# A change to a kernel

A Trainium2 kernel in raw Bass. Each change is traced through the code before it is run; then its result is given, and at the end why.

## The inputs

From the reference program:

~~~python
D_MODEL = 1024
BATCH = 1
SEQ = 1024
DEPTH = 1
DEC_BATCH = 8
DEC_SEQ = 8
PAST_LEN = 4096
PAGE_SIZE = 128
MLA_HEADS = 8
NOPE_DIM = 64
ROPE_DIM = 32
V_DIM = 64
Q_LORA = 384
KV_LORA = 256
MLA_WIDTH = MLA_HEADS * V_DIM
MLA_SCALE = (NOPE_DIM + ROPE_DIM) ** -0.5
ROPE_THETA = 10000.0
Q_BLOCK = 128
CONV_DIM = D_MODEL // 2
CONV_WIDTH = 3
MEM_LEN = 256
X_HEADS = 4
X_HEAD_DIM = 128
X_WIDTH = X_HEADS * X_HEAD_DIM
X_SCALE = X_HEAD_DIM ** -0.5
N_BRANCH = 3
NORM_EPS = 1e-6
DEEPNORM_ALPHA = (2 * DEPTH) ** 0.25
DEEPNORM_BETA = (8 * DEPTH) ** -0.25
NEG_INF = -1e30
SPLIT_SIZES = (Q_LORA, KV_LORA, ROPE_DIM, MLA_WIDTH,
               CONV_DIM, CONV_DIM, CONV_DIM, CONV_DIM,
               X_WIDTH, X_WIDTH, N_BRANCH * D_MODEL)
IN_COLS = int(sum(SPLIT_SIZES))
SPLIT_POINTS = tuple(int(v) for v in np.cumsum(SPLIT_SIZES)[:-1])
kernel_name = "hybrid_mla_shortconv_memxattn_step"
~~~

The reference program's inputs, by name, type and shape:

~~~text
x_prompt: float32 [1, 1024, 1024]
x_sample: float32 [8, 8, 1024]
mem_prompt: float32 [1, 256, 1024]
cache_ckv: float32 [1, 320, 128, 256]
cache_kr: float32 [1, 320, 128, 32]
cache_conv: float32 [1, 8, 2, 512]
cache_mem_k: float32 [1, 8, 256, 4, 128]
cache_mem_v: float32 [1, 8, 256, 4, 128]
page_table: int32 [8, 32]
w_in: float32 [1, 1024, 7328]
q_norm_g: float32 [1, 384]
kv_norm_g: float32 [1, 256]
w_uq: float32 [1, 384, 768]
w_uk: float32 [1, 256, 8, 64]
w_uv: float32 [1, 256, 8, 64]
conv_w: float32 [1, 3, 512]
w_mk: float32 [1, 1024, 512]
w_mv: float32 [1, 1024, 512]
w_p_mla: float32 [1, 512, 1024]
w_p_conv: float32 [1, 512, 1024]
w_p_x: float32 [1, 512, 1024]
w_o: float32 [1, 1024, 1024]
ln_g: float32 [1, 1024]
ln_b: float32 [1, 1024]
~~~

## The kernel

This version passes the check below. Parts that the changes do not touch are left out, as marked.

~~~python
from contextlib import ExitStack
import numpy as np
import concourse.bass as bass
from concourse import mybir
F32 = mybir.dt.float32
F32R = mybir.dt.float32r
I32 = mybir.dt.int32
ALU = mybir.AluOpType
ACT = mybir.ActivationFunctionType
AX = mybir.AxisListType.X
P = 128
BANK = 512
# ... lines 13 to 15 left out
SEQ, DECB, DECS, MEM = 1024, 8, 8, 256
CONV_W = 3
NS = DECB * DECS
T = SEQ + NS
NPT = SEQ // P
NT = NPT + 1
PAST, PAGE = 4096, 128
NPAGES = PAST // PAGE
H, NOPE, ROPE, VD = 8, 64, 32, 64
QK = NOPE + ROPE
HALF = ROPE // 2
QL, KVL = 384, 256
QT, CT = QL // P, KVL // P
MLAW, CONVD, XH, XD = H * VD, D // 2, 4, 128
XW = XH * XD
LAT = QL + KVL + ROPE
# ... lines 32 to 35 left out
NEG = -1e30
# ... lines 37 to 51 left out
def rows(i):
    return P if i < NPT else NS
# ... lines 54 to 58 left out
    def __call__(self, name, shape, dt=F32):
# ... lines 60 to 65 left out
def project_latents(nc, ps, a, k, at):
# ... lines 67 to 76 left out
    k["uq"], k["ukv"] = m("p2_uq", [P, QT, H * QK]), m("p2_kv", [P, 2, CT, H * VD])
# ... lines 78 to 86 left out
    assert w_at + 4 * (2 * QT * H * QK + 4 * CT * H * VD) <= w_at + 8 * KT * LAT
    m = Map(nc, w_at)
    k["uqh"], k["uql"] = m("p2_uqh", [P, QT, H * QK], F32R), m("p2_uql", [P, QT, H * QK], F32R)
    k["kvh"], k["kvl"] = m("p2_kvh", [P, 2, CT, H * VD], F32R), m("p2_kvl", [P, 2, CT, H * VD], F32R)
# ... lines 91 to 96 left out
    krt, krs = m("p2_krt", [P, NT, ROPE]), m("p2_krs", [P, NT, ROPE])
    k["kr"] = m("p2_kr", [P, NT, ROPE])
# ... lines 99 to 108 left out
    def t_place(n):
        return (n % (NGR // 2)) // 2, n // (NGR // 2), slice(n % 2 * GW, (n % 2 + 1) * GW)
    w_in = a["w_in"][0]
    with ExitStack() as c:
        sem = lambda n: k["sem"]("p1_" + n)
# ... lines 114 to 130 left out
        def _(sp):
# ... lines 132 to 140 left out
            def t_store(n):
                z, _ = t_set(n)
                kt, pp, cols = t_place(n)
                cols = slice(pp * PW + cols.start, pp * PW + cols.stop)
# ... lines 145 to 202 left out
        def _(pe):
# ... lines 204 to 218 left out
            def latents(i, chunks):
                r, b = rows(i), 4 + 2 * (i % 2)
                tok = slice(i * P, i * P + r)
# ... lines 222 to 258 left out
            for h in range(XH):
                for n, (t0, tn) in enumerate(PIECES):
# ... lines 261 to 263 left out
                    wc = slice(h * P, (h + 1) * P)
# ... lines 265 to 324 left out
        def _(dve):
            dve.memset(blank[:, :], 0.0).then_inc(blanked, 1)
            dve.memset(k["ssq"][NS:P, NT - 1, :], 1.0).then_inc(zeroed, 2)
# ... lines 328 to 331 left out
            def x_lo(i):
# ... lines 333 to 335 left out
                tok = slice(i * P, i * P + r)
                dve.tensor_tensor(xl[:, :, tok], src[:, :, 0:r], f32(xh[:, :, tok]), ALU.subtract).then_inc(xl_done, 1)
            def make(n):
# ... lines 339 to 348 left out
                dve.tensor_tensor(f[:, :, :].rearrange("p (k h) w -> p k h w", k=2), by_block(xh), by_block(xl), ALU.add
# ... lines 350 to 374 left out
            for j, n in ((0, QL), (1, KVL)):
                last = dve.tensor_scalar(ms[:, :, j:j + 1], k["ssq"][:, :, j:j + 1], 1.0 / n, EPS, ALU.mult, ALU.add)
# ... lines 377 to 403 left out
            for tt, r in ((slice(0, NPT), P), (slice(NPT, NT), NS)):
                dve.tensor_tensor(krt[0:r, tt], raw[0:r, tt], k["cos"][0:r, tt], ALU.mult)
                dve.tensor_tensor(krs[0:r, tt, 0:HALF], raw[0:r, tt, HALF:ROPE], k["sin"][0:r, tt, 0:HALF], ALU.mult)
                dve.tensor_tensor(krs[0:r, tt, HALF:ROPE], raw[0:r, tt, 0:HALF], k["sin"][0:r, tt, HALF:ROPE],
                                  ALU.mult).then_inc(kr_step, 1)
            dve.wait_ge(kr_step, 2)
            dve.tensor_tensor(kr[:, 0:NPT], krt[:, 0:NPT], krs[:, 0:NPT], ALU.add)
            dve.tensor_tensor(kr[0:NS, NPT], krt[0:NS, NPT], krs[0:NS, NPT], ALU.add)
            make(NGR // 2 + 6)
            dve.wait_ge(normed, NT)
            dve.tensor_copy(k["cn"][:, :], tok[0:NS, NPT, QL:QL + KVL])
            make(NGR // 2 + 7)
        @block.gpsimd
        def _(pool):
            for u in range(NW):
                hi, lo, t = halves(u)
                pool.wait_ge(wh_done, u + 1)
                mine = slice(0, CUT if u < KT else XW)
# ... lines 422 to 428 left out
def key_ends(k, u):
    cols = slice(u // 4 * BANK, (u // 4 + 1) * BANK)
# ... lines 431 to 434 left out
def keys_product(pe, ps, k, u):
    tokens = slice(u // 4 * BANK, (u // 4 + 1) * BANK)
    pair = slice(u % 4 * P, (u % 4 + 1) * P)
    for t in range(CT):
        for n, (w, x) in enumerate(((k["kvh"], k["gh"]), (k["kvl"], k["gh"]), (k["kvh"], k["gl"]))):
            last = pe.matmul(ps[:, key_bank(u), :], w[:, 0, t, pair], x[:, t, tokens],
                             start=(t == 0 and n == 0), stop=(t == CT - 1 and n == 2))
# ... lines 442 to 445 left out
def make_qkv(nc, ps, a, k, at, block):
    uqh, uql, kvh, kvl, kr, tok = k["uqh"], k["uql"], k["kvh"], k["kvl"], k["kr"], k["tok"]
    assert at <= k["qkv_at"] - 4 * (2 * QT * H * QK + 4 * CT * H * VD)
    ch = Map(nc, at)("p2_ch", [P, 2, QT, P], F32R)
    m = Map(nc, k["qkv_low"])
    t1, t2 = m("p2_t1", [P, H, ROPE]), m("p2_t2", [P, H, ROPE])
    cl = m("p2_cl", [P, 2, QT, P], F32R)
    assert m.at <= k["high"]
    gh, gl = k["gh"], Map(nc, k["qkv_at"])("p2_gl", [P, CT, SEQ], F32R)
    k["gl"] = gl
    m = Map(nc, k["qkv_at"] + 2 * 4 * 2 * (QT + CT) * P)
    qh, ql = m("p3_qh", [QK, 2, SEQ], F32R), m("p3_ql", [QK, 2, SEQ], F32R)
    kh, kl = m("p3_kh", [QK, 2, SEQ], F32R), m("p3_kl", [QK, 2, SEQ], F32R)
    k["split"] = qh, ql, kh, kl
    k["split_at"] = k["qkv_at"] + 2 * 4 * 2 * (QT + CT) * P
# ... lines 461 to 463 left out
    with ExitStack() as c:
        sem = lambda n: k["sem"]("p2_" + n)
# ... lines 466 to 474 left out
        def head_ends(n):
            part = HEAD_PARTS[n]
            cols = slice((part % 2) * BANK, (part % 2 + 1) * BANK)
            bank = (2, 3, 0, 1)[n]
            if part < 2:
                return ps[0:QK, bank, :], [qh[:, 0, cols]], [ql[:, 0, cols]]
            return (ps[0:ROPE, bank, :], [kh[NOPE:QK, s, cols] for s in range(2)],
                    [kl[NOPE:QK, s, cols] for s in range(2)])
        @block.sync
        def _(sp):
            sp.dma_start(a["new_ckv_p"][0, 0].rearrange("(t p) c -> p t c", p=P),
                         tok[:, 0:NPT, QL:QL + KVL]).then_inc(out, 16)
            sp.dma_start(a["new_ckv_s"][0].rearrange("b s c -> (b s) c"),
                         tok[0:NS, NPT, QL:QL + KVL]).then_inc(out, 16)
            sp.dma_start(a["new_kr_p"][0, 0].rearrange("(t p) c -> p t c", p=P), kr[:, 0:NPT, :]).then_inc(out, 16)
            sp.dma_start(a["new_kr_s"][0].rearrange("b s c -> (b s) c"), kr[0:NS, NPT, :]).then_inc(out, 16)
            sp.wait_ge(out, 64)
        @block.tensor
        def _(pe):
            def turn(p):
# ... lines 495 to 499 left out
                for t in range(QT + CT):
# ... lines 501 to 503 left out
                if i == NPT:
                    last = pe.transpose(ps[0:ROPE, 2 * s + 1, CT * P:CT * P + r], kr[0:r, i, :], k["ident"][0:r, 0:r])
                last.then_inc(turned, 1)
            def queries(p):
# ... lines 508 to 512 left out
                for half in range(2):
                    cols = slice(half * 4 * QK, (half + 1) * 4 * QK)
# ... lines 515 to 519 left out
            def values(p):
                if p > 1:
                    pe.wait_ge(v_kept, p - 1)
                tokens = slice((p - 1) * P, p * P)
                for t in range(CT):
                    for n, (x, w) in enumerate(((gh, kvh), (gh, kvl), (gl, kvh))):
                        last = pe.matmul(ps[:, 7, :], x[:, t, tokens], w[:, 1, t, :],
                                         start=(t == 0 and n == 0), stop=(t == CT - 1 and n == 2))
# ... lines 528 to 561 left out
        def _(act):
            def hi(p):
# ... lines 564 to 569 left out
                c1 = ps[:, 2 * s + 1, 0:CT * P].rearrange("p (t w) -> p t w", w=P)
# ... lines 571 to 573 left out
                else:
                    nc.scalar.activation(k["cnT"][:, :, :], c1[:, :, 0:r], ACT.Copy)
                    last = nc.scalar.activation(k["krT"][:, :], ps[0:ROPE, 2 * s + 1, CT * P:CT * P + r], ACT.Copy)
                last.then_inc(ch_done, 1)
            def keep_q(p):
# ... lines 579 to 581 left out
                for half in range(2):
                    cols = slice(half * 4 * QK, (half + 1) * 4 * QK)
# ... lines 584 to 618 left out
        def _(dve):
            def lo(p):
# ... lines 621 to 625 left out
                c1 = ps[:, 2 * s + 1, 0:CT * P].rearrange("p (t w) -> p t w", w=P)
                last = dve.tensor_tensor(cl[:, s, :, 0:r], c0[:, :, 0:r], f32(ch[:, s, :, 0:r]), ALU.subtract)
                if p:
                    tokens = slice((p - 1) * P, p * P)
                    last = dve.tensor_tensor(gl[:, :, tokens], c1, f32(gh[:, :, tokens]), ALU.subtract)
                last.then_inc(cl_done, 1)
            def rope(p):
# ... lines 633 to 638 left out
                cos = k["cos"][0:r, i, :].unsqueeze(1).broadcast_to([r, H, ROPE])
                sin = k["sin"][0:r, i, :].unsqueeze(1).broadcast_to([r, H, ROPE])
                dve.tensor_tensor(t1[0:r], qr, cos, ALU.mult)
                dve.tensor_tensor(t2[0:r, :, 0:HALF], qr[:, :, HALF:ROPE], sin[:, :, 0:HALF], ALU.mult)
                dve.tensor_tensor(t2[0:r, :, HALF:ROPE], qr[:, :, 0:HALF], sin[:, :, HALF:ROPE], ALU.mult).then_inc(q_rope, 1)
                dve.wait_ge(q_rope, 2 * p + 1)
                dve.tensor_tensor(qr, t1[0:r], t2[0:r], ALU.add).then_inc(q_rope, 1)
# ... lines 646 to 668 left out
def prompt_attention(nc, ps, a, k, at, block):
# ... lines 670 to 673 left out
    qh, ql, kh, kl = k["split"]
    PR, PT, LAG = 8, 4, 3
# ... lines 676 to 681 left out
    blocks = [(h, j) for h in range(H) for j in BLOCKS]
    NB = len(blocks)
    units = [(h, 2 * j + e) for h, j in blocks for e in range(2)]
    NU = len(units)
    n_chunks = lambda n: units[n][1] // 4 + 1
    def turns(g):
        h = g // 4 + 1
        return [("turn", h, part) for part in ((1,), (2, 3), (0,), ())[g % 4]] if g < NB and h < H else []
# ... lines 690 to 707 left out
        both = [(2 * m, 0), (2 * m, 1), (2 * m + 1, 0), (2 * m + 1, 1)]
        return both if m < j else [both[0], both[1], both[3]]
    with ExitStack() as c:
        sem = lambda n: k["sem"]("p3_" + n)
# ... lines 712 to 723 left out
        def turn_ends(item):
            _, n, part = item
            cols = slice((part % 2) * BANK, (part % 2 + 1) * BANK)
            if part < 2:
                return ps[0:QK, 4 + place[item] % 2, :], qh[:, n % 2, cols], ql[:, n % 2, cols]
# ... lines 729 to 741 left out
        def _(pe):
# ... lines 743 to 762 left out
            def scores(n):
# ... lines 764 to 774 left out
                q = slice(i * P, (i + 1) * P)
                for ck in range(i // 4 + 1):
                    k0, kn = ck * BANK, min(BANK, (i + 1) * P - ck * BANK)
                    for j, (x, w) in enumerate(((qh, kh), (qh, kl), (ql, kh))):
# ... lines 779 to 781 left out
            def values(item):
# ... lines 783 to 786 left out
                if c == 0:
                    pe.wait_ge(k_kept, H)
# ... lines 789 to 824 left out
        def _(act):
            def high(item):
                if item[2] < 2:
                    act.wait_ge(turned, place[item] + 1)
                else:
                    act.wait_ge(k_kept, H // 2 + item[1] // 2 + 1)
# ... lines 831 to 874 left out
        def _(dve):
# ... lines 876 to 886 left out
            def row_max(n):
# ... lines 888 to 892 left out
                dve.tensor_tensor(src[:, w - P:w], src[:, w - P:w], k["causal"][:, :], ALU.add).then_inc(masked, 1)
                dve.wait_ge(masked, n + 1)
                dve.tensor_reduce(nmax[:, n % PR:n % PR + 1], src[:, 0:w], AX, ALU.max, negate=True).then_inc(maxed, 1)
# ... lines 896 to 900 left out
            def join(g):
# ... lines 902 to 909 left out
                dve.tensor_tensor(out[:, q0:QB], ps[0:VD, 6 + g % 2, q0:QB], low[:, g % 2, q0:QB],
                                  ALU.add).then_inc(y_done, 1)
# ... lines 912 to 930 left out
        def _(pool):
            for n in range(NU):
# ... lines 933 to 936 left out
G = NPAGES // 4
NG = DECB * G
S, LAG, AHEAD, NSC, IN_FLIGHT = 4, G, 6, G + 4, 4
# ... lines 940 to 942 left out
def decode_space(nc, k, at):
    e = {}
    m = Map(nc, at)
    e["qlat"], e["qrope"] = m("p5_qlat", [P, CT, DECB, H * DECS]), m("p5_qrope", [P, DECB, H * DECS])
    e["mask"] = m("p5_mask", [H * DECS, DECB, NS])
    e["rows"], e["rot_rows"] = m("p5_rows", [P, NR, 2], I32), m("p5_rot_rows", [P, NR], I32)
    e["row_in"] = m("p5_row_in", [P, 1])
    e["raw_r"] = m("p5_rawr", [P, RAWR, ROTK * ROPE])
    e["raw_r_end"] = m.at
    e["end"] = k["top"] + 4 * QT * H * QK - 4 * ROWK * NAT * KVL
    assert m.at <= e["end"]
    m = Map(nc, e["end"])
    e["raw_c"] = m("p5_rawc", [P, NAT, ROWK, KVL])
    e["raw_in"] = [k["sem"](f"p5_raw_in{j}") for j in range(NAT)]
    e["raw_r_in"] = [k["sem"](f"p5_raw_r_in{j}") for j in range(RAWR)]
# ... lines 958 to 964 stand in the diff
KEYS_EARLY = (7, 11, 15, 19, 23, 27, 32, 32)
def key_slot(n):
    return (n + S) % (2 * S)
def raw_slot(h):
    return (h + NAT - 2) % NAT
def turn_key_group(dve, e, n):
    h, part = n // 2, slice(n % 2 * 4, n % 2 * 4 + 4)
# ... lines 972 to 974 left out
def turn_rotary(dve, e, n):
# ... lines 976 to 978 left out
    return dve.transpose(e["rT"][:, x:x + 2].rearrange("p x a w -> p (x a w)"),
                         e["raw_r"][:, r % RAWR, half * ROWK * ROPE:(half + 1) * ROWK * ROPE])
# ... lines 981 to 998 left out
def cross_prompt(nc, ps, a, k, at, e, clear_old):
# ... lines 1000 to 1002 left out
    wuk, qlat, qrope = k["ukv"][:, 0], e["qlat"], e["qrope"]
# ... lines 1004 to 1008 left out
    wukT, qsT = m("p5_wukT", [NOPE, H, KVL]), m("p5_qsT", [NOPE, H, NS])
# ... lines 1010 to 1014 left out
    assert m.at <= TOP - 4 * 2 * CT * H * VD
    KV_BANK, LAT_BANK, KT_BANK = ((7, 4), (5, 6)), (1, 2), (0, 3)
    units = [(4 * b + i, h) for b in range(NPT // 4) for h in range(XH) for i in range(4)]
    NU = len(units)
    k["y_x_rest"] = (*units[NU - 4], 5 + (NU // 4 - 1) % 2)
    with ExitStack() as c:
        sem = lambda n: k["sem"]("p4_" + n)
# ... lines 1022 to 1035 left out
        def _(sp):
# ... lines 1037 to 1044 left out
            for t in range(CT):
                for z in range(4):
                    sp.dma_start(k["q_kept"][:, :, 4 * t + z, :].rearrange("b r w -> r b w"),
                                 qlat[32 * z:32 * (z + 1), t, :, :]).then_inc(q_stored, 16)
            sp.wait_ge(q_stored, 16 * 4 * CT)
# ... lines 1050 to 1057 left out
        def _(pe):
# ... lines 1059 to 1077 left out
            for h in range(H):
                last = pe.transpose(ps[0:QK, 0, h * NS:(h + 1) * NS], k["q_s"][:, h * QK:(h + 1) * QK],
                                    k["ident"][0:NS, 0:NS])
            last.then_inc(q_turned, 1)
            for t in range(CT):
                for j in range(H // 2):
# ... lines 1084 to 1089 left out
            for t in range(CT):
                for half in range(2):
                    memory(1, wv_low, [2 + 2 * t + half])
                    for h in range(4 * half, 4 * half + 4):
                        last = pe.matmul(ps[:, LAT_BANK[t], h * NS:(h + 1) * NS], wukT[:, h, t * P:(t + 1) * P],
# ... lines 1095 to 1120 left out
            def values(f):
# ... lines 1122 to 1124 left out
                pe.wait_ge(pt_done, 2 * f + 2)
                if f >= 2:
                    pe.wait_ge(y_kept, f - 1)
                for j in range(MT):
# ... lines 1129 to 1154 stand in the diff
                act.wait_ge(turned, z + 1)
                nc.scalar.activation(memTh[:, 2 * z:2 * z + 2, :], ps[:, z, :].rearrange("p (t w) -> p t w", w=MEM),
                                     ACT.Copy).then_inc(mh_done, 1)
            def w_high(kind, t):
# ... lines 1159 to 1188 left out
                act.wait_ge(o_done, f + 1)
                nc.scalar.activation(k["y_x"][:, h, i * P:i * P + BANK], ps[:, 5 + f % 2, :], ACT.Copy).then_inc(y_kept, 1)
            for n in range(NU + 6):
                if n < NU:
# ... lines 1193 to 1199 stand in the diff
            by_seq = lambda x: x.rearrange("p b (h w) -> p h b w", w=DECS)
            def mem_low(z):
                dve.wait_ge(mh_done, z + 1)
                cols = slice(2 * z, 2 * z + 2)
# ... lines 1204 to 1213 left out
            q = ps[:, 0, :].rearrange("p (h w) -> p h w", w=NS)
            dve.tensor_copy(qsT[:, :, :], q[0:NOPE])
            for j in range(4):
                last = dve.tensor_copy(by_seq(qrope[j * ROPE:(j + 1) * ROPE]),
                                       q[NOPE:QK].rearrange("p h (b w) -> p h b w", w=DECS))
            last.then_inc(q_kept, 1)
            dve.wait_ge(uk_turned, 1)
            for z in range(2):
                for t in range(CT):
# ... lines 1223 to 1229 left out
            dve.tensor_scalar(e["rot_rows"][:, :], e["rot_rows"][:, :], float(RPP), e["row_in"][:, :], ALU.mult, ALU.add
                              ).then_inc(rot_rows_done, 1)
            dve.wait_ge(rot_rows_done, 1)
            for s in range(2):
                last = dve.tensor_scalar(e["rows"][:, :, s], e["rot_rows"][:, :], 2.0, float(s), ALU.mult, ALU.add)
            last.then_inc(rows_done, 1)
            dve.wait_ge(lat_done, 1)
            for t in range(CT):
                last = dve.tensor_copy(by_seq(qlat[:, t]),
                                       ps[:, LAT_BANK[t], :].rearrange("p (h b w) -> p h b w", b=DECB, w=DECS))
# ... lines 1240 to 1244 left out
            for n in range(NU + 1):
                if n < NU:
# ... lines 1247 to 1249 left out
                    dve.tensor_reduce(nmax[:, n % PR:n % PR + 1], ps[:, n % 3, 0:MEM], AX, ALU.max,
# ... lines 1251 to 1296 left out
def late_space(nc, k, e, at, dec_at):
# ... lines 1298 to 1303 left out
    assert m.at <= at + 4 * (2 * NT * ROPE + CT * NS + NS + KVL) == dec_at
# ... lines 1305 to 1310 left out
    x_in = [k["sem"](f"p7_x_in{z}") for z in range(3)]
# ... lines 1312 to 1323 left out
def decode_attention(nc, ps, a, k, at, e, late, clear_old):
    R = H * DECS
# ... lines 1326 to 1328 left out
    qlat, qrope, mask, wuv = e["qlat"], e["qrope"], e["mask"], k["ukv"][:, 1]
    q_rows, q_in = e["q_rows"], e["q_in"]
    kT, rT = e["kT"], e["rT"]
    m = Map(nc, at + 8 * S * P * (NB + 1))
    sc, zero = m("p5_sc", [P, NSC, HK]), m("p5_zero", [P, HK])
    sn = mask
    pt = m("p5_pt", [P, 2, 2, 2, P])
    ptn = m("p5_ptn", [NS, 2, R])
    gmax, nmax, mh = m("p5_gmax", [P, DECB, G + 2]), m("p5_nmax", [P, 2]), m("p5_mh", [P, 2])
    tots, tot, rec = m("p5_tots", [P, 2, G + 1]), m("p5_tot", [P, 2]), m("p5_rec", [P, 2])
    tlow, tsum = m("p5_tlow", [R, 2]), m("p5_tsum", [R, 2])
    on, pair_id = m("p5_on", [P, KVL]), m("p5_pair_id", [P, R])
    oT = m("p5_oT", [P, CT, H, NS])
    SIDE = 4
    def bank_at(n):
        return 4 if n // S == 1 else 0
# ... lines 1345 to 1349 left out
    with ExitStack() as c:
        sem = lambda n: k["sem"]("p5_" + n)
# ... lines 1352 to 1354 left out
                                                 sem("exped"))
        tot_done, tot_shift, tot_sum, rec_low, recd = (sem("tot_done"), sem("tot_shift"), sem("tot_sum"),
                                                       sem("rec_low"), sem("recd"))
        p_turned, pt_done, pv_done = sem("p_turned"), sem("pt_done"), sem("pv_done")
# ... lines 1359 to 1366 stand in the diff
            body = flat[:, 0:(DECB - 1) * step].rearrange("p (b w) -> p b w", w=step)
            return body[:, :, 0:DECS], flat[:, (DECB - 1) * step:]
        @block.sync
        def _(sp):
            for b in range(2, DECB):
                sp.wait_ge(scored, (b - 1) * G // S)
# ... lines 1373 to 1378 left out
            for blk, part in X_EARLY:
                if mid and late["x_free"](blk, part) >= NG - LAG:
                    sp.wait_ge(scored, NG // S)
# ... lines 1382 to 1384 left out
                sp.wait_ge(pv_done, late["x_free"](blk, part))
                load_x(sp, k, late, blk, part)
        @block.tensor
        def _(pe):
            def turn_side(j):
                if j:
                    pe.wait_ge(side_kept, j)
                pe.wait_ge(exped, j * (G + 1) + 1)
                last = pe.transpose(ps[0:NS, SIDE, 0:R], sn[:, j, :], k["ident"][0:R, 0:R])
                if j == 1:
                    pe.wait_ge(cleared, 1)
                if 0 < j < DECB - 1:
                    last = turn_out(j - 1)
                last.then_inc(side_turned, 1)
            def turn_out(b):
                pe.wait_ge(o_normed, b + 1)
                for t in range(CT):
                    last = pe.matmul(ps[:, SIDE, (1 + t) * R:(2 + t) * R], on[:, t * P:(t + 1) * P], pair_id[:, :],
                                     start=True, stop=True)
                return last
            def scores(n, part):
                b = n // G
                x = key_slot(n)
                cols = lambda i, f: ps[f * R:(f + 1) * R, bank_at(n) + i, 0:S * 64].rearrange("p (x w a) -> p x a w", x=S, a=2)
                if 0 in part:
# ... lines 1410 to 1416 stand in the diff
                for d in part:
                    for f in range(2):
                        for i in range(4):
                            rows = slice(32 * i, 32 * (i + 1))
                            last = pe.matmul(cols(i, f), q_rows[rows, b % 2, d, :],
                                             kT[rows, x:x + S, 2 * f:2 * f + 2, d, :], start=(d == 0), stop=False,
                                             tile_position=(32 * i, f * R))
                if NB - 1 not in part:
                    return
                for f in range(2):
                    for i in range(4):
                        rows = slice(32 * i, 32 * (i + 1))
# ... lines 1429 to 1436 stand in the diff
                    last = pe.transpose(ps[:, probs_at(p)[0], w * P:(w + 1) * P],
                                        sc[:, (p + w // 2) % NSC, w % 2:HK:2],
                                        k["ident"][:, :])
                last.then_inc(p_turned, 1)
            def values(n):
                b, g = n // G, n % G
                pe.wait_ge(pt_done, n // 2 + 1)
                to, held = acc(b), probs_at(n - n % 2)[1]
                if g == 0:
# ... lines 1446 to 1448 left out
                    pe.matmul(ps[0:R, to, 0:KVL], ptn[:, b % 2, :], k["cn"][:, :], start=True, stop=False)
                for f in range(2):
                    for e in range(2):
                        last = pe.matmul(ps[e * R:(e + 1) * R, to, 0:KVL], held[:, n % 2, f, e * R:(e + 1) * R],
                                         raw_c[:, raw_slot(n // 2), 4 * (n % 2) + 2 * e + f, :], start=(g == 0 and f == 0 and e == 1),
                                         stop=(g == G - 1 and f == 1))
                last.then_inc(pv_done, 1)
            def pair(p):
                values(p)
                values(p + 1)
            for n in range(0, NG, S):
                p = n - LAG
                if p == 0:
                    scores(n, range(NB))
                    turn_side(0)
                    turn_probs(0)
                elif p > 0 and p % G == 0:
                    scores(n, range(NB // 2))
                    turn_side(p // G)
                    turn_probs(p)
# ... lines 1469 to 1474 stand in the diff
                    if p % G == 0:
                        turn_probs(p + 4)
                    pair(p + 2)
            turn_side(DECB - 1)
            turn_probs(NG - G)
            for p in range(NG - G, NG, 2):
# ... lines 1481 to 1483 left out
                if p == NG - G:
# ... lines 1485 to 1489 left out
            for h in range(H):
                for t in range(CT):
                    last = pe.matmul(ps[0:VD, 7, h * NS:(h + 1) * NS], wuv[:, t, h * VD:(h + 1) * VD], oT[:, t, h, :],
                                     start=(t == 0), stop=(t == CT - 1))
            last.then_inc(y_done, 1)
        def out_cols(b):
            src = ps[:, SIDE, R:(1 + CT) * R].rearrange("p (t h w) -> p t h w", h=H, w=DECS)
            return [(oT[:, t, :, b * DECS:(b + 1) * DECS], src[:, t]) for t in range(CT)]
        @block.scalar
        def _(act):
            def side(j):
                act.wait_ge(side_turned, j + 1)
                last = nc.scalar.activation(ptn[:, j % 2, :], ps[0:NS, SIDE, 0:R], ACT.Copy)
# ... lines 1503 to 1513 left out
            def exps(b, g):
# ... lines 1515 to 1517 left out
                r = R if g < 0 else P
                x = sn[:, b, :] if g < 0 else sc[:, (b * G + g) % NSC, :]
                nc.scalar.activation(x, x, ACT.Exp, bias=nmax[0:r, b % 2:b % 2 + 1],
                                     accum_out=tots[0:r, b % 2, g + 1:g + 2]).then_inc(exped, 1)
            def finish(b):
                act.wait_ge(pv_done, (b + 1) * G)
# ... lines 1524 to 1527 left out
            nc.scalar.activation(k["y_x"][:, h, i * P:i * P + BANK], ps[:, bank, :],
                                 ACT.Copy).then_inc(rest_kept, 1)
            for b in range(DECB - 1):
                p = b * G
# ... lines 1532 to 1544 left out
            for g in range(-1, G):
                exps(DECB - 1, g)
        @block.vector
        def _(dve):
            def keys(n):
                if n >= 2 * S:
                    dve.wait_ge(scored, (n - 2 * S) // S + 1)
                turn_key_group(dve, e, n)
                turn_key_group(dve, e, n + 1)
                turn_rotary(dve, e, n).then_inc(keys_done, 1)
            def keys_at(n):
# ... lines 1556 to 1561 stand in the diff
                if n >= NSC:
                    dve.wait_ge(p_turned, (n - NSC) // 2 + 1)
                by_row = lambda x: x.rearrange("p (i w) -> p i w", i=4)
                src = ps[:, bank_at(n):bank_at(n) + 4, n % S * 64:(n % S + 1) * 64]
                dve.tensor_tensor_reduce(by_row(sc[:, n % NSC, :]), src, by_row(zero[:, :]), 1.0, -3e38, ALU.add, ALU.max,
# ... lines 1567 to 1572 stand in the diff
                    dve.tensor_reduce(mh[R:P, s:s + 1], gmax[R:P, b, 0:G], AX, ALU.max).then_inc(upper, 1)
                    dve.wait_ge(upper, b + 1)
                    if b >= 2:
                        dve.wait_ge(low_max, b - 1)
                    dve.tensor_copy(gmax[0:R, b, G + 1:G + 2], mh[R:P, s:s + 1]).then_inc(shifted, 1)
                    dve.wait_ge(shifted, b + 1)
                    if b == 0:
                        dve.wait_ge(new_maxed, 1)
                    elif b >= 2:
                        dve.wait_ge(exped, (b - 1) * (G + 1))
                    dve.tensor_reduce(nmax[0:R, s:s + 1], gmax[0:R, b, :], AX, ALU.max, negate=True).then_inc(low_max, 1)
                    dve.wait_ge(low_max, b + 1)
                    dve.tensor_copy(nmax[R:P, s:s + 1], nmax[0:R, s:s + 1]).then_inc(maxed, 1)
# ... lines 1586 to 1590 left out
            def total(b):
                s = b % 2
                one = lambda x, lo, hi: x[lo:hi, s:s + 1]
                dve.wait_ge(exped, (b + 1) * (G + 1))
# ... lines 1595 to 1597 left out
                dve.tensor_reduce(tot[:, s:s + 1], tots[:, s, :], AX, ALU.add).then_inc(tot_done, 1)
                dve.wait_ge(tot_done, b + 1)
                dve.tensor_copy(one(tlow, 0, R), one(tot, R, P)).then_inc(tot_shift, 1)
                dve.wait_ge(tot_shift, b + 1)
                dve.tensor_tensor(one(tsum, 0, R), one(tot, 0, R), one(tlow, 0, R), ALU.add).then_inc(tot_sum, 1)
                dve.wait_ge(tot_sum, b + 1)
                dve.reciprocal(one(rec, 0, R), one(tsum, 0, R)).then_inc(rec_low, 1)
                dve.wait_ge(rec_low, b + 1)
                dve.tensor_copy(one(rec, R, P), one(rec, 0, R)).then_inc(recd, 1)
            def side(j):
                dve.wait_ge(side_turned, j + 1)
                dve.tensor_copy(ptn[:, j % 2, :], ps[0:NS, SIDE, 0:R]).then_inc(side_kept, 1)
            def finish(b):
                dve.wait_ge(pv_done, (b + 1) * G)
                dve.wait_ge(recd, b + 1)
                dve.tensor_scalar(on[:, :], ps[:, acc(b), 0:KVL], rec[:, b % 2:b % 2 + 1], None, ALU.mult).then_inc(o_normed, 1)
            def place_out(b):
                dve.wait_ge(o_turned, b - DECB + 3)
# ... lines 1616 to 1630 stand in the diff
            dve.memset(tots[:, :, :], 0.0).then_inc(cleared, 1)
# ... lines 1632 to 1639 stand in the diff
                for x in early_keys:
                    keys(x)
                for x in range(n, n + S):
                    keep_scores(x)
                for x in keys_at(n)[len(early_keys):]:
                    keys(x)
            side(DECB - 1)
            for p in range(NG - G, NG, 2):
                probs(p)
                if p == NG - G:
                    finish(DECB - 2)
                if p == NG - G + 2:
                    place_out(DECB - 2)
                if p == NG - G + 4:
# ... lines 1654 to 1660 left out
            for h in range(XH):
                dve.tensor_copy(q6[:, :, h, 0:DECS], k["qx_s"][:, h, :].rearrange("p (b s) -> p b s", s=DECS))
        @block.gpsimd
        def _(pool):
# ... lines 1665 to 1668 left out
            for n in range(0, NG, S):
                pool.wait_ge(scored, n // S + 1)
                fetch(n // 2 + 5)
                if n // S + RAWR + 1 < NR:
                    gather_rotary(nc, a, e, n // S + RAWR + 1)
# ... lines 1674 to 1692 left out
def merge_space(nc, k, at, late):
# ... lines 1694 to 1709 left out
    e["pd"] = [m(f"p7_pd{z}", [P, DECB, 2 + DECS]) for z in range(2)]
# ... lines 1711 to 1754 left out
def w_sum(dve, e, g, i):
    n = 2 * g
    first, second = e["sums"]
    if i == S1:
# ... lines 1759 to 1762 left out
        op = dve.tensor_tensor(first[:, :, :], raw_half(e, n, 1), raw_half(e, n + 1, 1), ALU.add)
# ... lines 1764 to 1786 left out
def cross_decode(nc, ps, a, k, at, e):
# ... lines 1788 to 1793 left out
    R = P // XH
# ... lines 1795 to 1808 left out
    with ExitStack() as c:
        sem = lambda n: k["sem"]("p6_" + n)
# ... lines 1811 to 1838 left out
        def _(pe):
# ... lines 1840 to 1849 left out
            def scores(b):
# ... lines 1851 to 1854 left out
                for h in range(XH):
                    last = pe.matmul(ps[h * R:(h + 1) * R, 4, 0:MEM], q[:, b, h, :], kT[:, b % 2, h, :], start=True,
                                     stop=True, tile_position=(0, h * R))
# ... lines 1858 to 1865 left out
            def values(b):
# ... lines 1867 to 1869 left out
                for j in range(MT):
                    for h in range(XH):
                        last = pe.matmul(ps[h * R:(h + 1) * R, 6, 0:XD], pt[:, b % 2, j, h * R:(h + 1) * R],
                                         kv(b)[:, 1, j, h * XD:(h + 1) * XD], start=(j == 0), stop=(j == MT - 1),
                                         tile_position=(0, h * R))
# ... lines 1875 to 1894 left out
        def _(act):
# ... lines 1896 to 1914 left out
            src = ps[0:VD, 7, :].rearrange("p (j z w) -> p j z w", z=2, w=NS)
# ... lines 1916 to 1928 left out
        def _(dve):
# ... lines 1930 to 1935 left out
            def maxima(b):
# ... lines 1937 to 1939 left out
                dve.tensor_reduce(nmax[:, b % 2:b % 2 + 1], ps[:, 4, 0:MEM], AX, ALU.max, negate=True
# ... lines 1941 to 1953 left out
            def keep_y(b):
                dve.wait_ge(o_turned, b + 1)
                src = ps[:, 7, 0:P].rearrange("p (h w) -> p h w", w=R)
                dve.tensor_copy(k["y_x"][:, :, SEQ + b * DECS:SEQ + (b + 1) * DECS], src[:, :, 0:DECS]).then_inc(y_kept, 1)
# ... lines 1958 to 1967 left out
def merge(nc, ps, a, k, e):
# ... lines 1969 to 1997 left out
    m_last = t("p8_m_last", [P, KT, NS])
    assert t.at <= set0[-1] + 4 * T
    w_o = Map(nc, e["wr_at"])("p8_w_o", [P, KT, D])
    two = [(slice(half * NS, (half + 1) * NS), slice(half * BANK, (half + 1) * BANK)) for half in range(2)]
# ... lines 2002 to 2012 left out
    STARTS = (A11, S1, A12)
    def banks(g, chain):
        lo = (2 * (g % 2), 4, 6)[chain]
        return slice(lo, lo + 2)
# ... lines 2017 to 2028 left out
    with ExitStack() as c:
        sem = lambda n: k["sem"]("p7_" + n)
# ... lines 2031 to 2076 left out
        def _(sp):
# ... lines 2078 to 2154 left out
            for part, half in two:
                sp.dma_start(g_two[part, :], a["ln_g"][:, half].broadcast_to([NS, BANK])).then_inc(ln_in, 16)
                sp.dma_start(b_two[part, :], a["ln_b"][:, half].broadcast_to([NS, BANK])).then_inc(ln_in, 16)
# ... lines 2158 to 2189 left out
        def _(pe):
            def product(g, i):
# ... lines 2192 to 2215 left out
                for z in range(2):
                    for t in range(KH):
                        for n, (part, v) in enumerate(((0, xh), (0, xl), (1, xh))):
                            last = pe.matmul(ps[:, lo + z, 0:PW], w[:, q % NW, part, t, :], v[:, t, z * PW:(z + 1) * PW],
                                             start=(i in STARTS and t == 0 and n == 0), stop=(t == KH - 1 and n == 2),
                                             skip_group_check=(i not in STARTS))
# ... lines 2222 to 2251 left out
            for i in range(NT):
# ... lines 2253 to 2271 left out
                for t in range(KT):
# ... lines 2273 to 2277 left out
                    mine = slice(i * P, i * P + r)
# ... lines 2279 to 2363 left out
        def _(dve):
            def add(g, o):
# ... lines 2366 to 2369 left out
                dve.tensor_tensor(dest(g, o), sums(g, chain), temp[part][:, :, :], ALU.add).then_inc(added[o], 1)
            n_silu = [0]
            n_conv = [0]
            def finish(g, o):
# ... lines 2374 to 2397 left out
                else:
# ... lines 2399 to 2403 left out
                    else:
# ... lines 2405 to 2407 left out
                        by_seq = lambda ap: ap.rearrange("p (b s) -> p b s", s=DECS)
                        last = dve.tensor_tensor(pd[tile][:, :, 2:2 + DECS], by_seq(v[:, 1, pn:PW]), by_seq(y[:, SEQ:T]),
                                                 ALU.mult)
                    last.then_inc(used, 1)
            def convolve(g, tile):
# ... lines 2413 to 2418 left out
                y_d = y[:, SEQ:T].rearrange("p (b s) -> p b s", s=DECS)
                for n in range(CONV_W):
                    tap = cw[:, n, j:j + 1]
                    for src, dst in ((x_p[:, n:n + SEQ], y[:, 0:SEQ]), (x_d[:, :, n:n + DECS], y_d)):
                        if n:
                            last = dve.scalar_tensor_tensor(out=dst, in0=src, scalar=tap, in1=dst, op0=ALU.mult, op1=ALU.add)
# ... lines 2425 to 2430 left out
                dve.tensor_copy(st[:, j, 2:2 + 2 * DECB].rearrange("p (b k) -> p b k", k=2), x_d[:, :, DECS:DECS + 2]
# ... lines 2432 to 2457 left out
            for g in range(NGRP):
# ... lines 2459 to 2474 left out
                add(g, 0)
# ... lines 2476 to 2481 left out
                add(g, 1)
# ... lines 2483 to 2489 left out
                add(g, 2)
# ... lines 2491 to 2496 left out
            for p in range(NJ):
# ... lines 2498 to 2519 left out
                if bi:
                    dve.wait_ge(freed, NP * (p + 1))
                    dst, z = mt[:, d, :], stage[:, d % 2, :]
                    if bi == 1:
                        dve.tensor_tensor(dst, dst, z, ALU.add).then_inc(summed, 1)
                    else:
                        dve.wait_ge(summed, d + 1)
                        dve.tensor_tensor(z, z, dst, ALU.add).then_inc(zed, 1)
# ... lines 2528 to 2537 left out
            for d in range(KT):
                last = dve.tensor_tensor(m_last[:, d, :], f32(mh[:, d, SEQ:T]), f32(ml[d][:, SEQ:T]), ALU.add)
# ... lines 2540 to 2543 left out
            for i in range(NT):
# ... lines 2545 to 2554 left out
                dve.scalar_tensor_tensor(out=h, in0=xr[0:r, s, 0:width], scalar=ALPHA, in1=src, op0=ALU.mult,
                                         op1=ALU.add).then_inc(h_done, 1)
# ... lines 2557 to 2561 left out
                if last_tile:
                    dve.tensor_copy(stats[0:NS, s, 1, :], stats[NS:P, s, 0, :])
                    dve.tensor_copy(stats[NS:P, s, 1, :], stats[0:NS, s, 0, :]).then_inc(shifted, 1)
# ... lines 2565 to 2567 left out
                dve.tensor_scalar(one(ve), mv[0:r, s, 1:2], EPS, None, ALU.add).then_inc(eps_in, 1)
# ... lines 2569 to 2574 left out
                dve.scalar_tensor_tensor(out=h, in0=h, scalar=one(rs), in1=b_w[0:r, :],
                                         op0=ALU.mult, op1=ALU.add).then_inc(ready, 1)
def hybrid_step(nc, a):
    with ExitStack() as c:
        ps = c.enter_context(nc.psum_tensor("ps", [P, 8, BANK], F32))
        keep = Map(nc, (nc.sbuf_base + 63) // 32 * 32)
        sems = []
        def sem(name):
            sems.append(nc.alloc_semaphore(name=name))
            return sems[-1]
# ... lines 2585 to 2595 left out
        k["q_kept"] = nc.dram_tensor("q_kept", [DECB, 32, KVL // 32, H * DECS], F32).ap()
        small = keep.at
        k |= {"ssq": keep("ssq", [P, NT, 2]), "q_s": keep("q_s", [NS, H * QK]), "qx_s": keep("qx_s", [P, XH, NS])}
# ... lines 2599 to 2601 left out
        k["y_x"], k["y_mla"] = keep("y_x", [P, XH, T]), keep("y_mla", [P, H // 2, T])
# ... lines 2603 to 2605 left out
        k["top"] = TOP - 4 * (QT * H * QK + 2 * CT * H * VD)
        attn = Map(nc, keep.at)
        k["cos"], k["sin"] = attn("cos", [P, NT, ROPE]), attn("sin", [P, NT, ROPE])
# ... lines 2609 to 2627 left out
        before = len(sems)
# ... lines 2629 to 2636 left out
def tables():
    pos = np.zeros((NT, P), np.float32)
    pos[:NPT] = np.arange(SEQ, dtype=np.float32).reshape(NPT, P)
    pos[NPT, :NS] = np.tile(PAST + np.arange(DECS, dtype=np.float32), DECB)
# ... lines 2641 to 2647 left out
    new = np.full((H, DECS, DECB, DECB, DECS), NEG)
# ... lines 2649 to 2651 left out
    new = new.reshape(H * DECS, DECB, NS)
# ... lines 2653 to 2671 left out
    for name, shape in _OUTS:
# ... lines 2673 to 2676 left out
~~~

## The check

Each version is built for the chip and then run in the instruction-level simulator with its race detector on. The run must end, and the outputs must be finite and agree with the reference within bounds. A version can fail by a data race, a semaphore race, a deadlock, NaN or inf, wrong values, a read of memory that it has not written, or a refusal by the build. The simulator fills memory that was never written with NaN and refuses most reads of bytes that still belong to an earlier tile.

## Change 1, to the kernel above

~~~diff
--- before.py
+++ after.py
@@ -958,7 +958,6 @@
     e["q_rows"] = Map(nc, k["q_rows_at"])("p5_q_rows", [P, 2, KVL // 32, H * DECS])
     e["q_in"] = [k["sem"](f"p5_q_in{j}") for j in range(2)]
     e["keys_done"] = k["sem"]("p5_keys_done")
-    e["new_scored"] = k["sem"]("p5_new_scored")
     m = Map(nc, k["keys_at"])
     e["kT"], e["rT"] = m("p5_kT", [P, 2 * S, 4, KVL // 32, 32]), m("p5_rT", [P, 2 * S, 4, 32])
     return e
@@ -1129,26 +1128,13 @@
                     last = pe.matmul(ps[:, 5 + f % 2, :], mkv[:, 1, j, h * P:(h + 1) * P], pt[:, f % 2, j, :],
                                      start=(j == 0), stop=(j == MT - 1))
                 last.then_inc(o_done, 1)
-            def new_scores(parts):
-                for part in parts:
-                    for b in range(DECB):
-                        own = slice(b * DECS, (b + 1) * DECS)
-                        ql, key = ((qlat[:, part, b, :], k["cnT"][:, part, own]) if part < CT else
-                                   (qrope[0:ROPE, b, :], k["krT"][:, own]))
-                        last = pe.matmul(ps[0:H * DECS, 7, own], ql, key, start=(part == 0 and b == 0),
-                                         stop=(part == CT), skip_group_check=True)
-                return last
-            for n in range(NU + 5):
+            for n in range(NU + 6):
                 if n < NU:
                     scores(n)
                 if 3 <= n < NU + 3:
                     turn_probs(n - 3)
-                if n >= 8 and n % 4 == 0:
+                if n >= 9 and n % 4 == 1:
                     values(n // 4 - 2)
-                if n == NU + 1:
-                    new_scores(range(CT))
-                if n == NU + 2:
-                    new_scores([CT]).then_inc(e["new_scored"], 1)
         @block.scalar
         def _(act):
             def mem_high(z):
@@ -1193,7 +1179,7 @@
                     exp(n)
                 if n >= 4 and n % 2 == 0 and n - 4 < NU:
                     keep_probs((n - 4) // 2)
-                if n >= 9 and n % 4 == 1 and n // 4 - 2 < NU // 4 - 1:
+                if n >= 11 and n % 4 == 3 and n // 4 - 2 < NU // 4 - 1:
                     keep_y(n // 4 - 2)
         @block.vector
         def _(dve):
@@ -1359,8 +1345,9 @@
         o_normed, o_turned, o_placed = sem("o_normed"), sem("o_turned"), sem("o_placed")
         rest_kept = sem("rest_kept")
         y_done, q6_clear = sem("y_done"), sem("q6_clear")
-        new_kept, new_maxed = sem("new_kept"), sem("new_maxed")
+        new_scored, new_kept, new_maxed = sem("new_scored"), sem("new_kept"), sem("new_maxed")
         block = c.enter_context(nc.Block())
+        new = ps[0:R, 5, 0:NS]
         def own_keys(x):
             step = NS + DECS
             flat = x.rearrange("p b w -> p (b w)")
@@ -1410,7 +1397,6 @@
                     pe.wait_ge(q_in[b % 2], 64 * (b // 2 + 1))
                     if n == S:
                         pe.wait_ge(rest_kept, 1)
-                        pe.wait_ge(new_maxed, 1)
                     else:
                         pe.wait_ge(s_done, S if n == 2 * S else n)
                     pe.wait_ge(keys_done, n // 2 + 2)
@@ -1429,8 +1415,19 @@
                         last = pe.matmul(cols(i, f), qrope[rows, b, :], rT[rows, x:x + S, 2 * f:2 * f + 2, :],
                                          start=False, stop=True, tile_position=(32 * i, f * R))
                 last.then_inc(scored, 1)
+            def new_scores():
+                for part in range(CT + 1):
+                    for b in range(DECB):
+                        own = slice(b * DECS, (b + 1) * DECS)
+                        ql, key = ((qlat[:, part, b, :], k["cnT"][:, part, own]) if part < CT else
+                                   (qrope[0:ROPE, b, :], k["krT"][:, own]))
+                        last = pe.matmul(new[:, own], ql, key, start=(part == 0 and b == 0), stop=(part == CT),
+                                         skip_group_check=True)
+                last.then_inc(new_scored, 1)
             def turn_probs(p):
                 pe.wait_ge(exped, p // G * (G + 1) + 3 + p % G)
+                if p == 0:
+                    pe.wait_ge(new_kept, 1)
                 if p >= 4:
                     pe.wait_ge(pt_done, p // 2 - 1)
                 for w in range(4):
@@ -1469,6 +1466,8 @@
                     scores(n, range(NB // 2, NB))
                 else:
                     scores(n, range(NB))
+                if n == S:
+                    new_scores()
                 if p >= 0:
                     turn_probs(p + 2)
                     pair(p)
@@ -1556,6 +1555,15 @@
                 if n <= S:
                     return ((2 * S, 2 * S + 2), (3 * S,))[n // S]
                 return [x for x in (n + AHEAD, n + AHEAD + 2) if x < NG]
+            def new_keys():
+                dve.wait_ge(new_scored, 1)
+                own = new.rearrange("p (b w) -> p b w", w=DECS)
+                body, last = own_keys(sn)
+                dve.tensor_tensor(body, own[:, 0:DECB - 1, :], body, ALU.add)
+                dve.tensor_tensor(last, own[:, DECB - 1, :], last, ALU.add).then_inc(new_kept, 1)
+                dve.wait_ge(new_kept, 1)
+                dve.tensor_reduce(gmax[0:R, 0:DECB - 1, G], body, AX, ALU.max)
+                dve.tensor_reduce(gmax[0:R, DECB - 1, G:G + 1], last, AX, ALU.max).then_inc(new_maxed, 1)
             def keep_scores(n):
                 b, g = n // G, n % G
                 dve.wait_ge(scored, n // S + 1)
@@ -1567,6 +1575,8 @@
                                          gmax[:, b, g:g + 1]).then_inc(s_done, 1)
                 if g == G - 1:
                     s = b % 2
+                    if b == 0:
+                        new_keys()
                     dve.wait_ge(s_done, n + 1)
                     if b >= 2:
                         dve.wait_ge(shifted, b - 1)
@@ -1616,15 +1626,6 @@
                 for to, src in out_cols(b):
                     last = dve.tensor_copy(to, src)
                 last.then_inc(o_placed, 1)
-            def new_keys():
-                dve.wait_ge(e["new_scored"], 1)
-                own = ps[0:R, 7, 0:NS].rearrange("p (b w) -> p b w", w=DECS)
-                body, last = own_keys(sn)
-                dve.tensor_tensor(body, own[:, 0:DECB - 1, :], body, ALU.add)
-                dve.tensor_tensor(last, own[:, DECB - 1, :], last, ALU.add).then_inc(new_kept, 1)
-                dve.wait_ge(new_kept, 1)
-                dve.tensor_reduce(gmax[0:R, 0:DECB - 1, G], body, AX, ALU.max)
-                dve.tensor_reduce(gmax[0:R, DECB - 1, G:G + 1], last, AX, ALU.max).then_inc(new_maxed, 1)
             dve.memset(zero[:, :], 0.0)
             dve.tensor_copy(pair_id[0:R, :], k["ident"][0:R, 0:R])
             dve.tensor_copy(pair_id[R:P, :], k["ident"][R:P, R:P])
@@ -1632,8 +1633,6 @@
             dve.wait_ge(cleared, 1)
             for n in range(0, NG, S):
                 p = n - LAG
-                if n == 0:
-                    new_keys()
                 if p >= 0 and p % G == S:
                     total(p // G)
                 early_keys = keys_at(n)[:1] if n > S else []
~~~

### Trace

1. Hunks in order.
- `decode_space`: drops `e["new_scored"]`.
- `cross_prompt` PE: drops `new_scores` (bank 7). The loop becomes `range(NU + 6)`, with `values` at `n % 4 == 1`, `n >= 9`.
- `cross_prompt` ACT: `keep_y` moves to `n % 4 == 3`, `n >= 11`.
- `decode_attention`: local semaphore `new_scored`, and `new = ps[0:R, 5, 0:NS]`, bank 5.
- PE `scores`: drops `pe.wait_ge(new_maxed, 1)` at `n == S`.
- PE: new `new_scores()`, called after the scores of `n == S`. `turn_probs(0)` gains `pe.wait_ge(new_kept, 1)`.
- DVE: `new_keys` reads `new` and is called inside `keep_scores` when `g == G - 1` and `b == 0`. The old definition and the call at `n == 0` go.

2. Constants. PAST 4096 over PAGE 128 gives NPAGES = 32, G = 8, NG = 64, S = 4, LAG = 8, NSC = 12. R = 64 and NS = 64. `bank_at(n)` is 0 for n = 0..3, 4 for n = 4..7, and 0 after that.

3. Do the new `cross_prompt` loops still cover everything? NU = 2 * 4 * 4 = 32. PE runs n = 0..37. `values` falls at n = 9, 13, ..., 37 with f = 0..7, so all eight blocks run. ACT `keep_y` falls at n = 11, ..., 35 with f = 0..6. The eighth, f = 7, is the `y_x_rest` one in bank 5 + 7 % 2 = 6, copied in `decode_attention`. Counts agree.

4. Can that schedule lock up? `values(2)` at PE n = 17 waits for `y_kept >= 1`, which comes from ACT n = 11. That `keep_y(0)` waits for `o_done >= 1`, from PE n = 9. `values(f)` needs `pt_done >= 2f + 2`, whose second `keep_probs` comes at ACT n = 4f + 6, and PE transposes 4f + 3 at n = 4f + 6, before 4f + 9. In the middle, f = 3: the probabilities are kept by ACT n = 18, the product is at PE n = 21 and the copy at ACT n = 23. At the end, f = 7: `keep_probs(15)` is at ACT n = 34 and the product at PE n = 37. Each wait points to an earlier pipeline step. No cycle shows in the printed lines.

5. Operands of the moved product. For part 0 and 1 it uses `qlat[:, part, b, :]` and `k["cnT"]`, for part 2 `qrope[0:ROPE, b, :]` and `k["krT"]`. All are written before or during `cross_prompt` and the same names are used as before. The output of 64 rows by 8 columns is fp32 in PSUM, which is legal for TensorE. Whether any left-out block barrier sits between the two functions matters little, as the old product read the same operands earlier.

6. Semaphore flow on the decode side. DVE `new_keys` waits for `new_scored >= 1`, after `keep_scores(7)` has issued its own reduction. PE raises `new_scored` after `scores(4)`, and the next PE wait that depends on DVE is at n = 8: `s_done >= S`, which is 4. DVE reaches 4 through `keep_scores(3)`, before it waits for `new_scored`. `turn_side(0)` needs `exped >= 1`, which needs the maxima of b = 0, formed after `new_keys`. `turn_probs(0)` needs `new_kept`, raised by the same call. `new_maxed` is met before `low_max` for b = 0. No deadlock here.

7. Who else uses bank 5 when `new` is written? This needs the PE issue order at n = 4. `scores(4, range(NB))` writes `cols(i, f)`, that is `ps[f * R:(f + 1) * R, bank_at(n) + i, 0:S * 64]`. With i = 1, f = 0 this is `ps[0:64, 5, 0:256]`. Its last matmul does `last.then_inc(scored, 1)`, so `scored` becomes 2.
Straight after it comes
`if n == S: new_scores()`,
whose matmuls write `new[:, own]`, that is `ps[0:64, 5, 8b:8b + 8]` for b = 0..7: partitions 0..63, bank 5, columns 0..63. Those columns belong to the score block of n = 4.

8. Does anything hold PE until DVE has taken those scores? The reader is `keep_scores(4)`: `dve.wait_ge(scored, n // S + 1)`, which is `scored >= 2`, then `src = ps[:, bank_at(n):bank_at(n) + 4, n % S * 64:(n % S + 1) * 64]`, i.e. `ps[:, 4:8, 0:64]`. It raises `s_done` to 5.
`new_scores()` is printed in full and contains no wait. The waits in `scores(4)` are on `q_in`, `rest_kept` and `keys_done`, and all stand before the read can even begin, since the reader needs that very product. The next PE wait on `s_done` comes at n = 8 and asks for only 4. So nothing orders the PE writes to bank 5 against the DVE read of the same words.

9. Could queue order save it? The Trainium skill's PSUM page says matmuls complete in program order, which makes the new product land after `scores(4)`, but says nothing for DVE against PE. The same page (PSUM bank collisions) says a TensorE write and a VectorE read of one bank and quadrant at the same time is a collision and must be guarded by a semaphore. The reads for n = 5, 6, 7 also enter bank 5, at columns 64..255, in the same quadrants 0 and 1, so even these share the bank with the unguarded writes.

10. Values on the way. The first new matmul has `start=True`, so it overwrites columns 0..7, and clears the bits of the bank in those quadrants, so later ones overwrite as well. If PE wins, one quarter of the scores of group 4 on partitions 0..63 is replaced by scores of new keys, which would be finite and wrong. The race is met before any output comparison.

11. Remaining places. The `pe.wait_ge(new_maxed, 1)` dropped at n = S guarded the old bank 7 region, which no longer exists, so that part closes. `new_keys` reads `new` after `new_scored`, and its PE successors in bank 5 are behind `turn_probs(0)`'s wait on `new_kept`. The definitions of `probs_at` and `acc` are left out, so the banks of the later users cannot be stated. `own_keys(sn)` and `gmax` are handled by the same engine with the same semaphores as before.

12. Weighing. The guard added on the later side (`new_kept`) protects the new product from being overwritten, while the earlier side is open: the new product overwrites live scores in bank 5, columns 0..63, before DVE has read them. This holds on every schedule as an unordered pair, and a race detector is expected to report it when PE reaches the product at n = 4. Wrong values would be the second symptom. The forecast is a data race in PSUM bank 5 between `new_scores` on TensorE and `keep_scores(4)` on VectorE.

Verdict before the run: it fails with a data race (chance of passing: 4 in 100).

### Result

The version failed with a data race.

~~~text
PsumBankConflict: PSUM bank conflict (core 0): DVE READ(ps) and the earlier PE WRITE(ps) both use PSUM bank 5, partitions 0-31, and nothing orders them: the earlier instruction is PE instruction #2324 and engine DVE is only synchronized with PE instructions through #2316.
Prior Instruction I-6039 :  PE Matmult out=[dt.float32@ps_set+2616:[[4096, 64], [1, 8]]] in=[dt.float32@cnT_58_set+56:[[128, 128], [1, 8]], dt.float32@p5_qlat_4719_set+448:[[1024, 128], [1, 64]]] start_tensor_calc=False stop_tensor_calc=False tile_size=(128, 64) tile_position=(0, 0) 
Current Instruction I-8015 : DVE TENSOR_TENSOR_REDUCE_ADD_MAX wait:S[p5_scored]>=2 out=[dt.float32@p5_sc_5809_set+1024:[[3072, 128], [1, 256]], dt.float32@p5_gmax_5813_set+4:[[80, 128], [1, 1]]] in=[dt.float32@ps_set+2048:[[4096, 128], [512, 4], [1, 64]], dt.float32@p5_zero_5810_set:[[256, 128], [1, 256]], -300000000000000000000000000000000000000, 1] isa_opcode=174 verify=True op_name=TENSOR_TENSOR_REDUCE_ADD_MAX rd1_en=True subdim=0 shape=CustomDveShape.TTSS imm2=0.0 row=1 perf_max=0 stateful=False 
~~~

## Trying a fix

Steps 7 and 8 found it: PE #2324, eight past #2316, is the part 0, b = 7 product at 2616 = 5 * 512 + 56; the DVE read is `keep_scores(4)`. A wait for `s_done` 8 inside `new_scores` frees bank 5 of all four reads.

~~~diff
--- before.py
+++ after.py
@@ -1417,4 +1417,5 @@
                 last.then_inc(scored, 1)
             def new_scores():
+                pe.wait_ge(s_done, 2 * S)
                 for part in range(CT + 1):
                     for b in range(DECB):
~~~

The eighth `s_done` comes from the reduction of `keep_scores(7)`, issued before `new_keys` waits for `new_scored`, and it needs only `scored` 2, which `scores(4)` raises first. So all reads of bank 5 finish before the product and no cycle forms. The remaining risk is in left-out lines: `late_space` may lay early-written tiles over `cnT` or `krT`, now read later, and other users of bank 5 are not all printed. A pass is likely. Chance of passing: 88 in 100.

The patched version passed the check.

The pass confirms that the wait removes the race and closes no cycle; the patched version was not run on a chip. It cures the fault: `s_done` 8 counts all four reads that enter bank 5. It also queues `scores(8)` behind a wait that it does not need; `new_scores()`, with its wait, could stand between `scores(8)` and `turn_side(0)`, a placement that was not run. The forecast guessed at `late_space`, most of which is left out; the pass reports no fault there.

## Why change 1 failed

The rule comes from the message and the Trainium skill's PSUM page: a TensorE write and a VectorE read in one bank and quadrant need a semaphore between them. Before the change the product stood in bank 7, and PE's wait for `new_maxed` at `n == S` held `scores(4)` until DVE had drained it.

On a chip, overlap gives `PSUM_COLLISION` and wrong reads, and an early PE write also destroys scores in bank 5.

The trace in hindsight. The forecast of the trace was right. Steps 7 and 8 decided it. Step 12 is false at "expected to report it when PE reaches the product at n = 4": the report came at DVE's read, with PE's matmul as the earlier instruction. Step 10 is loose at "so later ones overwrite as well": that holds only for the rest of part 0. Parts 1 and 2 find the bits set by part 0 and accumulate. Step 4 covers printed waits only. Step 5 is incomplete: that the old product read the same operands earlier shows that they were ready, not that nothing overwrites them before the later read. Step 11 leaves `probs_at` and `acc` open; the patched version passed with those lines unchanged. The runs settle the missing order, not step 10's wrong scores, since the failing run gave no output comparison.

To carry over. When a product is moved into a PSUM bank and quadrant that another engine still drains, find the wait that holds the write until that drain is over, or issue the write before the increment the drain waits for, in columns the intervening product leaves alone, provided that the two products do not come from different row tiles of one tiling mode.
